# A change to a kernel

A Trainium2 kernel in Tile for eight cores. Each change is traced through the code before it is run; then its result is given, and at the end why.

## The inputs

From the reference program:

~~~python
D_MODEL = 2048
BATCH = 1
SEQ = 256
DEPTH = 1
HEAD_DIM = 128
ATTN_WIDTH = D_MODEL // 2
N_ATTN_HEADS = ATTN_WIDTH // HEAD_DIM
CONV_WIDTH = D_MODEL - ATTN_WIDTH
CONV_K = 3
IN_WIDTH = 3 * ATTN_WIDTH + 3 * CONV_WIDTH
D_FF = ((8 * D_MODEL // 3 + 255) // 256) * 256
N_MOD = 9
Q_BLOCK = 128
FFN_RES = 0.5
EPS = 1e-6
kernel_name = "hymba_stickbreak_shortconv_macaron_adaln"
_drawn_inputs = setup_float32
def setup_float32(seed: int = 0) -> dict:
    key = jax.random.key(0)
    ks = jax.random.split(key, 13)
    f32 = jnp.float32
    def nrm(k, shape, scale):
        return jax.random.normal(k, shape, f32) * scale
    return {
        "x": nrm(ks[0], (BATCH, SEQ, D_MODEL), 1.0),
        "c": nrm(ks[1], (BATCH, D_MODEL), 1.0),
        "w_ada": nrm(ks[2], (DEPTH, D_MODEL, N_MOD * D_MODEL), 0.5 * D_MODEL ** -0.5),
        "b_ada": nrm(ks[3], (DEPTH, N_MOD * D_MODEL), 0.02),
        "w1_gu": nrm(ks[4], (DEPTH, D_MODEL, 2 * D_FF), D_MODEL ** -0.5),
        "w1_down": nrm(ks[5], (DEPTH, D_FF, D_MODEL), D_FF ** -0.5),
        "w_in": nrm(ks[6], (DEPTH, D_MODEL, IN_WIDTH), D_MODEL ** -0.5),
        "q_norm_w": 1.0 + nrm(ks[7], (DEPTH, HEAD_DIM), 0.02),
        "k_norm_w": 1.0 + nrm(ks[8], (DEPTH, HEAD_DIM), 0.02),
        "conv_w": nrm(ks[9], (DEPTH, CONV_K, CONV_WIDTH), CONV_K ** -0.5),
        "w_out": nrm(ks[10], (DEPTH, D_MODEL, D_MODEL), D_MODEL ** -0.5),
        "w2_gu": nrm(ks[11], (DEPTH, D_MODEL, 2 * D_FF), D_MODEL ** -0.5),
        "w2_down": nrm(ks[12], (DEPTH, D_FF, D_MODEL), D_FF ** -0.5),
    }
def setup_float32(seed=0):
    import zlib
    import numpy as np
    out = dict(_drawn_inputs(seed))
    spreads = {}
    factors = {'q_norm_w': 28.813, 'k_norm_w': 25.244}
    for name, (base, spread) in spreads.items():
        noise = np.random.default_rng([zlib.crc32(name.encode()), seed]).standard_normal(out[name].shape)
        drawn = base * np.exp(spread * noise) if base else spread * noise
        out[name] = __import__('jax').numpy.asarray(drawn.astype(out[name].dtype))
    for name, factor in factors.items():
        out[name] = (out[name] * factor).astype(out[name].dtype)
    return out
def setup_inputs():
    return {k: jnp.asarray(v).astype(jnp.bfloat16) for k, v in setup_float32(0).items()}
~~~

## The kernel

This version passes the check below.

~~~python
from concourse import mybir, bass
BF = mybir.dt.bfloat16
F32 = mybir.dt.float32
ACT = mybir.ActivationFunctionType
ALU = mybir.AluOpType
ET = mybir.EngineType
EPS = 1e-6
D = 2048
FF = 704
QUEUE = 800000
def input_shard_spec():
    ax = ("core_a", "core_b", "hbm")
    return {"w1_down": (None, ax, None), "w2_down": (None, ax, None), "w_in": (None, None, "core_a")}
def kernel(tc, ins, outs):
    nc = tc.nc
    out = outs[0]
    pid = None
    issued = []
    def dma(out, in_):
        i = nc.sync.dma_start(out=out, in_=in_)
        size = max(out.nbytes(), 1 << 15)
        ahead = 0
        for j, n in reversed(issued):
            ahead += n
            if ahead > QUEUE:
                tc.add_manual_dep(i.ins, j.ins.name, mybir.DependencyInfo(mybir.DependencyClass.Sync, mybir.DependencyReason.DATA), reason="load queue")
                break
        issued.append((i, size))
        return i
    v, s, g, pe = nc.vector, nc.scalar, nc.gpsimd, nc.tensor
    with tc.sbuf_pool(name="sb", bufs=1) as sb, tc.psum_pool(name="pp", bufs=8) as pp:
        def ps(cols=512, dt=F32):
            return pp.tile([128, cols], dt, name="ps", tag="ps")
        def T(shape, dt, name, **kw):
            return sb.tile(shape, dt, name=name, **kw)
        r_ss = [T([128, 8, 2], F32, "r_ss0")]
        bufU = [T([128, 2048], BF, f"bufU{h}") for h in range(2)]
        bufP = [T([128, 2048], BF, f"bufP{h}") for h in range(2)]
        bufH = [T([128, 2080 - 16 * h], BF, f"bufH{h}") for h in range(2)]
        view = lambda b, f: b[:, 0:8 * f].rearrange("p (r f) -> p r f", r=8)
        r_h1 = [view(bufU[i], 256) for i in range(2)]
        r_fin = r_h1
        r_a1 = [view(bufP[h], 256) for h in range(2)]
        r_a2 = r_a1
        r_mx = r_a1
        r_h2 = [view(bufH[h], 260 - 2 * h) for h in range(2)]
        r_h3 = r_h2
        r_ss = [r[:] for r in r_ss]
        recvs = r_ss + [b[:] for b in bufU + bufP + bufH]
        w_gu = T([128, 16, 2, FF], BF, "w_gu")
        w_mx = T([128, 16, 128], BF, "w_mx")
        w_dn = T([128, 6, D], BF, "w_dn")
        w_in = T([128, 16, 768], BF, "w_in")
        w_out = T([128, 16, 256], BF, "w_out")
        ada = {}
        ORDER = [1, 0, 2, 4, 3, 5, 7, 6, 8]
        brow = T([128, 256], BF, "brow")
        xin = T([128, 2, 256], BF, "xin")
        cin = T([128, 16], BF, "cin")
        cw = T([128, 2, 3], BF, "cw")
        sel = T([128, 8], F32, "sel")
        isat = T([128, 1], F32, "isat")
        qkw = T([128, 2], BF, "qkw")
        def load_ada(k):
            m = ORDER[k]
            ada[k] = T([128, 16, 256], BF, f"ada{k}", tag=f"ada{k % 3}")
            for a in range(4):
                dma(out=ada[k][:, 4 * a:4 * a + 4, :], in_=ins["w_ada"][0].rearrange("(p k) n -> p k n", k=16)[:, 4 * a:4 * a + 4, bass.ds(pid * 256 + D * m, 256)])
        def load_gu(w):
            wv = w_gu[:].rearrange("p (r i) h f -> p i r h f", i=2)
            gv = w.rearrange("(r i p) n -> p i r n", p=128, i=2)
            for i in range(2):
                for q in range(4):
                    for hf in range(2):
                        if small:
                            small.pop(0)()
                        dma(out=wv[:, i, 2 * q:2 * q + 2, hf, :], in_=gv[:, i, 2 * q:2 * q + 2, bass.ds(pid * FF + 5632 * hf, FF)])
        def mix_gu():
            for q in range(2):
                for hf in range(2):
                    v.tensor_copy(w_mx[:, 8 * q:8 * q + 8, 64 * hf:64 * hf + 64], w_gu[:, 8 * q:8 * q + 8, hf, 640:704])
        def load_dn(w, c0=0):
            for c in range(c0, 5):
                for e in range(2):
                    dma(out=w_dn[:, c, 1024 * e:1024 * e + 1024], in_=w[128 * c:128 * c + 128, 1024 * e:1024 * e + 1024])
            dma(out=w_dn[64:128, 5, :], in_=w[640:704, :])
        def load_cw(a):
            dma(out=cw[:, a, :], in_=ins["conv_w"][0].rearrange("k n -> n k")[bass.ds((pid & 3) * 256 + 128 * a, 128), :])
        small = [
            lambda: None,
            lambda: None,
            lambda: None,
            lambda: None,
            lambda: load_cw(0),
            lambda: load_cw(1),
            lambda: dma(out=qkw[:, 0:1], in_=ins["q_norm_w"].rearrange("o n -> n o")),
            lambda: dma(out=qkw[:, 1:2], in_=ins["k_norm_w"].rearrange("o n -> n o")),
            lambda: dma(out=isat[:], in_=sel[:, bass.ds(pid, 1)]),
        ]
        v.memset(brow[:], 0.0)
        v.memset(sel[:, 0:4], 1.0)
        v.memset(sel[:, 4:8], 0.0)
        v.memset(w_dn[0:64, 5, :], 0.0)
        for e in range(2):
            dma(out=w_dn[:, 0, 1024 * e:1024 * e + 1024], in_=ins["w1_down"][0, 0:128, 1024 * e:1024 * e + 1024])
        dma(out=cin[:], in_=ins["c"][0].rearrange("(p k) -> p k", k=16))
        pid = nc.sync.partition_id()
        dma(out=xin[:], in_=ins["x"][0].rearrange("(h p) n -> p h n", p=128)[:, :, bass.ds(pid * 256, 256)])
        load_ada(0)
        dma(out=brow[0:9, :], in_=ins["b_ada"][0].rearrange("(m n) -> m n", m=9)[:, bass.ds(pid * 256, 256)])
        load_ada(1)
        load_gu(ins["w1_gu"][0])
        load_dn(ins["w1_down"][0], 1)
        load_ada(2)
        def load_in():
            inv = ins["w_in"][0].rearrange("(k p) n -> p k n", p=128)
            for ty in range(3):
                for a in range(4):
                    dma(out=w_in[:, 4 * a:4 * a + 4, 256 * ty:256 * ty + 256], in_=inv[:, 4 * a:4 * a + 4, bass.ds((pid & 3) * 256 + 1024 * ty, 256)])
        def load_out():
            for a in range(4):
                dma(out=w_out[:, 4 * a:4 * a + 4, :], in_=ins["w_out"][0].rearrange("(k p) n -> p k n", p=128)[:, 4 * a:4 * a + 4, bass.ds(pid * 256, 256)])
        ident = T([128, 128], BF, "ident")
        identF = T([128, 128], F32, "identF")
        oneD = T([128, 128], BF, "oneD")
        onesF = T([128, 128], F32, "onesF")
        ones1 = T([128, 1], BF, "ones1")
        nhalf = T([128, 4], F32, "nhalf")
        maskM = T([128, 128], BF, "maskM")
        zer = T([128, 257], F32, "zer")
        s.preload_act_table(ACT.Silu)
        g.memset(identF[:], 0.0)
        g.affine_select(out=identF[:], in_=identF[:], compare_op=ALU.not_equal, fill=1.0, base=0, pattern=[[-1, 128]], channel_multiplier=1)
        g.memset(maskM[:], 0.0)
        g.affine_select(out=maskM[:], in_=maskM[:], compare_op=ALU.is_gt, fill=-1e30, base=0, pattern=[[-1, 128]], channel_multiplier=1)
        v.tensor_copy(ident[:], identF[:])
        v.memset(onesF[:], 1.0)
        v.memset(ones1[:], 1.0)
        v.memset(oneD[:], 1.0 / 128)
        v.memset(nhalf[:], -0.5)
        v.memset(zer[:], 0.0)
        v.memset(zer[:, 0:1], 1.0)
        with tc.collective(replica_groups=[list(range(8))], shared_outs=recvs, sems=24) as cc:
            semi = [0]
            def bcast(dst, src, a2a=False):
                sem = cc.sems[semi[0]]
                semi[0] += 1
                kw = dict(rearrange="R p S f -> S p R f") if a2a else dict(repeat="R p f -> S p R f")
                n = cc.remote_dma_broadcast_einops(dst, src[:], remote_sem=sem, **kw)
                return lambda: cc.wait_inc(sem, n, acquire=[dst])
            with tc.manual_schedule(engines={ET.PE, ET.SP, ET.Activation, ET.DVE, ET.Pool}):
                body(nc, tc, ins, out, locals())
def body(nc, tc, ins, out, L):
    v, s, g, pe = nc.vector, nc.scalar, nc.gpsimd, nc.tensor
    T, ps, bcast = L["T"], L["ps"], L["bcast"]
    ident, identF, oneD, onesF, ones1, nhalf, maskM, zer = (L[k] for k in ("ident", "identF", "oneD", "onesF", "ones1", "nhalf", "maskM", "zer"))
    w_gu, w_mx, w_dn, w_in, w_out, ada, ORDER, brow = (L[k] for k in ("w_gu", "w_mx", "w_dn", "w_in", "w_out", "ada", "ORDER", "brow"))
    xin, cin, cw, qkw, isat = (L[k] for k in ("xin", "cin", "cw", "qkw", "isat"))
    r_ss, r_h1, r_a1, r_h2, r_mx, r_h3, r_a2, r_fin = (L[k] for k in ("r_ss", "r_h1", "r_a1", "r_h2", "r_mx", "r_h3", "r_a2", "r_fin"))
    mm = pe.matmul
    load_ada, load_in, load_out, load_gu, load_dn = (L[k] for k in ("load_ada", "load_in", "load_out", "load_gu", "load_dn"))
    mix_gu = L["mix_gu"]
    cact = T([128, 16], BF, "cact")
    s.activation(cact[:], cin[:], ACT.Silu)
    def warm(n):
        p = ps()
        for _ in range(n):
            mm(p[:], lhsT=oneD[:], rhs=oneD[:].unsqueeze(1).to_broadcast([128, 4, 128]), start=True, stop=True)
    mod = {}
    def mods(k):
        m = ORDER[k]
        p = ps(2)
        for i in range(2):
            for kk in range(16):
                mm(p[:, i:i + 1], lhsT=ada[k][:, kk, 128 * i:128 * i + 128], rhs=cact[:, kk:kk + 1], start=(kk == 0), stop=False)
            mm(p[:, i:i + 1], lhsT=brow[:, 128 * i:128 * i + 128], rhs=ident[:, m:m + 1], start=False, stop=True)
        t = T([128, 2], F32, f"mod{m}")
        if m in (1, 4, 7):
            v.tensor_scalar(t[:], p[:], 1.0, None, ALU.add)
        elif m in (2, 8):
            v.tensor_scalar(t[:], p[:], 0.5, None, ALU.mult)
        else:
            v.tensor_copy(t[:], p[:])
        mod[m] = t
    X0 = T([128, 2, 256], F32, "X0", tag="Xa")
    X1 = T([128, 2, 256], F32, "X1")
    pt = ps(512, BF)
    for i in range(2):
        for h in range(2):
            pe.transpose(pt[:, 256 * i + 128 * h:256 * i + 128 * h + 128], xin[:, h, 128 * i:128 * i + 128], ident[:])
    v.tensor_copy(X0[:].rearrange("p i t -> p (i t)"), pt[:])
    def ssq_sq(k, X, halves):
        t0, t1 = 128 * halves[0], 128 * halves[-1] + 128
        sq = T([128, 2, t1 - t0], BF, f"sq{k}", tag="sq", bufs=1)
        s.activation(sq[:], X[:, :, t0:t1], ACT.Square, scale=D ** -0.5)
        return sq
    def ssq_mm(sq, dst, split=False):
        n = sq.shape[-1] // 128
        p = ps(2)
        for a in range(n):
            for i in range(2):
                mm(p[:, a:a + 1], lhsT=sq[:, i, 128 * a:128 * a + 128], rhs=ones1[:], start=(i == 0), stop=(i == 1))
        if split:
            v.tensor_scalar(dst[:, 0:1], p[:, 0:1], EPS / 8, None, ALU.add)
            v.scalar_tensor_tensor(dst[:, 1:2], p[:, 0:1], EPS / 8, dst[:, 0:1], ALU.add, ALU.subtract)
        else:
            v.tensor_scalar(dst, p[:, 0:n], EPS / 8, None, ALU.add)
    def norm_recv(k, src, split=False):
        n = 1 if split else src.shape[-1]
        ms = T([128, n], F32, f"ms{k}")
        if split:
            v.tensor_reduce(ms[:], src, mybir.AxisListType.XY, ALU.add)
        else:
            v.tensor_reduce(ms[:], src.rearrange("p r n -> p n r"), mybir.AxisListType.X, ALU.add)
        r = T([128, n], F32, f"r{k}")
        g.tensor_tensor(r[:], ms[:], nhalf[:, 0:n], ALU.pow)
        p = ps(256)
        for a in range(n):
            dg = T([128, 128], F32, f"dg{k}_{a}", tag=f"dg{a}")
            v.tensor_scalar(dg[:], identF[:], r[:, a:a + 1], None, ALU.mult)
            mm(p[:, 128 * a:128 * a + 128], lhsT=onesF[:], rhs=dg[:], start=True, stop=True)
        return p
    def norm_bc(k, h):
        p = norm_recv(k, r_h2[h][:, :, 258 - 2 * h:260 - 2 * h], True)
        rs = T([128, 128], F32, f"rs{k}", tag=f"rs{(k - 1) % 2}")
        s.activation(rs[:], p[:, 0:128], ACT.Copy)
        return rs
    def h_send(k, h, X, sc, sh, dst, fill=lambda: None):
        n = 129 - h
        hb = T([128, 2 * n + 2], BF, f"hb{k}", tag=f"hb{h}")
        hv = hb[:, 0:2 * n].rearrange("p (i t) -> p i t", i=2)
        x = X[:, :, 128 * h:128 * h + 128]
        sq = ssq_sq(k, X, [h])
        if h == 0:
            v.tensor_copy(hv[:, :, 128:129], sh[:].rearrange("p (i o) -> p i o", o=1))
        s.activation(hv[:, 0, 0:128], x[:, 0, :], ACT.Copy, scale=sc[:, 0:1])
        v.tensor_scalar(hv[:, 1, 0:128], x[:, 1, :], sc[:, 1:2], None, ALU.mult)
        fill()
        ssq_mm(sq, hb[:, 2 * n:2 * n + 2], True)
        return bcast(dst, hb)
    def hk(buf, h, kc):
        n = 129 - h
        return buf[h][:, kc // 2, n * (kc % 2):n * (kc % 2) + n]
    ss0 = T([128, 2], F32, "ss0")
    ssq_mm(ssq_sq(0, X0, [0, 1]), ss0[:])
    w = bcast(r_ss[0], ss0)
    mods(0)
    load_ada(3)
    w()
    R = norm_recv(0, r_ss[0])
    xr = T([128, 2, 256], F32, "xr", tag="P")
    for i in range(2):
        v.tensor_tensor(xr[:, i, :], X0[:, i, :], R[:], ALU.mult)
    mods(1)
    load_ada(4)
    load_in()
    hb1 = T([128, 2, 256], BF, "hb1")
    s.activation(hb1[:, 0, :], xr[:, 0, :], ACT.Identity, scale=mod[1][:, 0:1], bias=mod[0][:, 0:1])
    v.tensor_scalar(hb1[:, 1, :], xr[:, 1, :], mod[1][:, 1:2], mod[0][:, 1:2], ALU.mult, ALU.add)
    h1w = [bcast(r_h1[i], hb1[:, i, :]) for i in range(2)]
    pg = [ps() for _ in range(6)]
    warm(8)
    for i in range(2):
        h1w[i]()
        for r in range(8):
            kc = 2 * r + i
            rhs = r_h1[i][:, r, :]
            last = kc == 15
            for c in range(5):
                for hf in range(2):
                    mm(pg[c][:, 256 * hf:256 * hf + 256], lhsT=w_gu[:, kc, hf, 128 * c:128 * c + 128], rhs=rhs,
                       start=(kc == 0 and hf == 0), stop=last, skip_group_check=True)
    mix_gu()
    for kc in range(16):
        mm(pg[5][:, 0:256], lhsT=w_mx[:, kc, :], rhs=r_h1[kc % 2][:, kc // 2, :], start=(kc == 0), stop=(kc == 15))
    act = T([128, 6, 256], BF, "act")
    v.memset(act[0:64, 5, :], 0.0)
    def glu(gp, up, dst, lo=0, src_lo=None):
        n = dst.shape[-1]
        sg = T([128, 256], F32, "sg", tag="sg", bufs=2)
        s.activation(sg[lo:128, 0:n], gp, ACT.Silu)
        v.tensor_tensor(dst, sg[lo:128, 0:n], up, ALU.mult)
    for c in range(5):
        glu(pg[c][:, 0:256], pg[c][:, 256:512], act[:, c, :])
    glu(pg[5][0:64, 0:256], pg[5][64:128, 0:256], act[64:128, 5, :], lo=64)
    load_out()
    dsrc = [T([128, 8, 256], BF, f"dsrc{h}") for h in range(2)]
    pq = {}
    def down_q(h, q, blocks=(0, 1, 2, 3)):
        if 0 in blocks:
            pq[h, q] = ps()
        p = pq[h, q]
        for b in blocks:
            kc = 4 * q + b
            for c in range(6):
                mm(p[:, 128 * b:128 * b + 128], lhsT=w_dn[:, c, 128 * kc:128 * kc + 128], rhs=act[:, c, 128 * h:128 * h + 128], start=(c == 0), stop=(c == 5))
        if 3 not in blocks:
            return
        o = dsrc[h][:, 2 * q:2 * q + 2, :].rearrange("p s f -> p (s f)")
        if q % 2:
            s.activation(o, p[:], ACT.Copy)
        else:
            v.tensor_copy(o, p[:])
    def sum8(recv, wait):
        wait()
        p = ps(256)
        for r in range(8):
            mm(p[:], lhsT=ident[:], rhs=recv[:, r, :], start=(r == 0), stop=(r == 7))
        return p
    def resid(X, p, gain, Xp, h):
        for i in range(2):
            v.scalar_tensor_tensor(X[:, i, 128 * h:128 * h + 128], p[:, 128 * i:128 * i + 128], gain[:, i:i + 1], Xp[:, i, 128 * h:128 * h + 128], ALU.mult, ALU.add)
    s.preload_act_table(ACT.Sigmoid)
    h2w, ssw = [None, None], [None, None]
    def mid(h, w):
        p = sum8(r_a1[h], w)
        resid(X1, p, mod[2], X0, h)
    def pay(h, fill=lambda: None):
        h2w[h] = h_send(1 + h, h, X1, mod[4], mod[3], r_h2[h], fill)
    cvg = T([128, 1], F32, "cvg")
    g.tensor_scalar(cvg[:], isat[:], -1.0, 1.0, ALU.mult, ALU.add)
    cwf = T([128, 2, 3], F32, "cwf")
    g.tensor_scalar(cwf[:], cw[:], cvg[:], None, ALU.mult)
    qkf = T([128, 1], F32, "qkf")
    g.tensor_tensor(qkf[:], qkw[:, 0:1], qkw[:, 1:2], ALU.mult)
    g.tensor_scalar(qkf[:], qkf[:], 128 ** -0.5, -1.0, ALU.mult, ALU.add)
    g.tensor_scalar(qkf[:], qkf[:], isat[:], 1.0, ALU.mult, ALU.add)
    cu = T([128, 2, 258], BF, "cu")
    g.memset(cu[:, :, 0:2], 0.0)
    cdiag = T([128, 3, 2, 128], BF, "cdiag")
    for k in range(3):
        for a in range(2):
            v.tensor_scalar(cdiag[:, k, a, :], ident[:], cwf[:, a, k:k + 1], None, ALU.mult)
    kT = T([128, 2, 256], BF, "kT")
    vS = T([128, 2, 256], BF, "vS")
    p_ = T([128, 2, 258], F32, "p_")
    P = T([128, 2, 258], F32, "P")
    shw = T([128, 3, 2], F32, "shw")
    shq = T([128, 2], F32, "shq")
    st = [dict(), dict()]
    def proj(h, slot, blocks=(0, 1)):
        if slot == 0:
            h2w[h]()
        n = 129 - h
        if 0 in blocks:
            st[h][slot] = ps()
        p = st[h][slot]
        for a in blocks:
            for kc in range(16):
                mm(p[:, n * a:n * a + n], lhsT=w_in[:, kc, 256 * slot + 128 * a:256 * slot + 128 * a + 128], rhs=hk(r_h2, h, kc), start=(kc == 0), stop=(kc == 15))
    def ev(h, slot):
        d = st[h]
        n = 129 - h
        pv = d[slot][:, 0:2 * n].rearrange("p (a t) -> p a t", a=2)
        if h == 0:
            v.tensor_copy(shw[:, slot, :].rearrange("p (a o) -> p a o", o=1), pv[:, :, 128:129])
            if slot == 0:
                v.tensor_scalar(shq[:], shw[:, 0, :], qkf[:], None, ALU.mult)
        t = T([128, 2, 128], F32, f"t{h}{slot}", tag=f"t{slot}")
        v.tensor_tensor(t[:], pv[:, :, 0:128], d["R"][:].unsqueeze(1).to_broadcast([128, 2, 128]), ALU.mult)
        if slot == 0:
            qT = T([128, 2, 128], BF, f"qT{h}")
            sq = T([128, 2, 128], BF, f"sqq{h}", tag="sqq")
            for a in range(2):
                s.activation(sq[:, a, :], t[:, a, :], ACT.Square, bias=shw[:, 0, a:a + 1])
            for a in range(2):
                s.activation(qT[:, a, :], t[:, a, :], ACT.Identity, scale=qkf[:], bias=shq[:, a:a + 1])
            d.update(qT=qT, sqq=sq)
        elif slot == 1:
            kk = T([128, 2, 128], F32, f"kk{h}", tag="kk")
            sq = T([128, 2, 128], BF, f"sqk{h}", tag="sqk")
            for a in range(2):
                s.activation(sq[:, a, :], t[:, a, :], ACT.Square, bias=shw[:, 1, a:a + 1])
            for a in range(2):
                v.tensor_scalar(kk[:, a, :], t[:, a, :], shw[:, 1, a:a + 1], None, ALU.add)
            d.update(kk=kk, sqk=sq)
        else:
            vT = T([128, 2, 128], BF, f"vT{h}")
            for a in range(2):
                s.activation(vT[:, a, :], t[:, a, :], ACT.Identity, bias=shw[:, 2, a:a + 1])
            d.update(vT=vT)
            v.tensor_tensor(cu[:, :, 2 + 128 * h:130 + 128 * h], d["kk"][:], vT[:], ALU.mult)
    def qn1(h):
        d = st[h]
        p = ps(4)
        for e, sq in enumerate((d["sqq"], d["sqk"])):
            for a in range(2):
                mm(p[:, 2 * e + a:2 * e + a + 1], lhsT=sq[:, a, :], rhs=oneD[:, 0:1], start=True, stop=True)
        ms = T([128, 4], F32, f"msk{h}")
        v.tensor_scalar(ms[:], p[:, 0:4], EPS, None, ALU.add)
        rq = T([128, 6], F32, f"rq{h}")
        g.tensor_tensor(rq[:, 0:4], ms[:], nhalf[:, 0:4], ALU.pow)
        g.tensor_scalar(rq[:, 4:6], rq[:, 0:2], -1.0, None, ALU.mult)
        d.update(rq=rq)
    def qn2(h):
        d = st[h]
        p = ps(256)
        for a in range(2):
            dg = T([128, 128], F32, f"dgk{h}{a}", tag=f"dg{a}")
            v.tensor_scalar(dg[:], identF[:], d["rq"][:, 2 + a:3 + a], None, ALU.mult)
            mm(p[:, 128 * a:128 * a + 128], lhsT=onesF[:], rhs=dg[:], start=True, stop=True)
        v.tensor_tensor(kT[:, :, 128 * h:128 * h + 128], d["kk"][:], p[:].rearrange("p (a t) -> p a t", a=2), ALU.mult)
    def vtr(h):
        d = st[h]
        p = ps(256, BF)
        for a in range(2):
            pe.transpose(p[:, 128 * a:128 * a + 128], d["vT"][:, a, :], ident[:])
        s.activation(vS[:, :, 128 * h:128 * h + 128], p[:].rearrange("p (a t) -> p a t", a=2), ACT.Copy)
    def zz(h):
        d = st[h]
        N = 128 * (h + 1)
        z = ps()
        sg = T([128, 2, 256], F32, f"sz{h}", tag="sz")
        at = T([128, 2, 256], BF, f"at{h}", tag="at")
        g.memset(p_[:, :, N:N + 1], 0.0)
        for a in range(2):
            mm(z[:, 256 * a + N - 128:256 * a + N], lhsT=ident[:], rhs=maskM[:], start=(a == 0), stop=False, skip_group_check=True)
            mm(z[:, 256 * a:256 * a + N], lhsT=d["qT"][:, a, :], rhs=kT[:, a, 0:N], start=False, stop=True, skip_group_check=True)
        for a in range(2):
            zv = z[:, 256 * a:256 * a + N]
            s.activation(p_[:, a, 0:N], zv, ACT.Sigmoid, scale=d["rq"][:, 4 + a:5 + a])
            s.activation(sg[:, a, 0:N], zv, ACT.Sigmoid, scale=d["rq"][:, a:a + 1])
            v.tensor_tensor_scan(P[:, a, 1:N + 1][:, ::-1], p_[:, a, 1:N + 1][:, ::-1], zer[:, 0:N], 0.0, ALU.mult, ALU.add)
            v.tensor_tensor(at[:, a, 0:N], sg[:, a, 0:N], P[:, a, 1:N + 1], ALU.mult)
        d.update(at=at)
    def conv(h):
        d = st[h]
        p = ps(256)
        for a in range(2):
            for k in range(3):
                mm(p[:, 128 * a:128 * a + 128], lhsT=cdiag[:, k, a, :], rhs=cu[:, a, k + 128 * h:k + 128 + 128 * h], start=(k == 0), stop=(k == 2))
        y = T([128, 256], F32, f"y{h}", tag="y")
        v.tensor_tensor(y[:], p[:], d["qT"][:].rearrange("p a t -> p (a t)"), ALU.mult)
        d.update(y=y)
    def aT(h):
        d = st[h]
        pa = ps(512, BF)
        for a in range(2):
            for b in range(h + 1):
                pe.transpose(pa[:, 256 * a + 128 * b:256 * a + 128 * b + 128], d["at"][:, a, 128 * b:128 * b + 128], ident[:])
        t_ = T([128, 2, 256], BF, f"aT{h}", tag="aT")
        N = 128 * (h + 1)
        pv = pa[:].rearrange("p (a s) -> p a s", a=2)
        s.activation(t_[:, 0, 0:N], pv[:, 0, 0:N], ACT.Copy)
        v.tensor_copy(t_[:, 1, 0:N], pv[:, 1, 0:N])
        d.update(aT=t_)
    def av(h):
        d = st[h]
        po = ps(256)
        for a in range(2):
            for b in range(h + 1):
                mm(po[:, 128 * a:128 * a + 128], lhsT=vS[:, a, 128 * b:128 * b + 128], rhs=d["aT"][:, a, 128 * b:128 * b + 128], start=(b == 0), stop=(b == h))
        ob = T([128, 256], BF, f"ob{h}")
        v.scalar_tensor_tensor(ob[:], po[:], isat[:], d["y"][:], ALU.mult, ALU.add)
        d["w"] = bcast(r_mx[h], ob)
    h3w, ss3 = [None, None], [None, None]
    X2 = T([128, 2, 256], F32, "X2", tag="Xa")
    def outp(h):
        st[h]["w"]()
        p = ps(256)
        for i in range(2):
            for kc in range(16):
                mm(p[:, 128 * i:128 * i + 128], lhsT=w_out[:, kc, 128 * i:128 * i + 128], rhs=r_mx[h][:, kc // 2, 128 * (kc % 2):128 * (kc % 2) + 128], start=(kc == 0), stop=(kc == 15))
        resid(X2, p, mod[5], X1, h)
    def pay3(h, fill=lambda: None):
        h3w[h] = h_send(3 + h, h, X2, mod[7], mod[6], r_h3[h], fill)
    for q in range(4):
        down_q(0, q)
    wA = bcast(r_a1[0], dsrc[0], a2a=True)
    mods(2)
    load_ada(5)
    down_q(1, 0)
    down_q(1, 1)
    mods(3)
    load_ada(6)
    mid(0, wA)
    mods(4)
    load_ada(7)
    load_gu(ins["w2_gu"][0])
    pay(0, lambda: down_q(1, 2, (0, 1)))
    down_q(1, 2, (2, 3))
    down_q(1, 3)
    wB = bcast(r_a1[1], dsrc[1], a2a=True)
    warm(3)
    proj(0, 0)
    st[0]["R"] = norm_bc(1, 0)
    ev(0, 0)
    proj(0, 1)
    ev(0, 1)
    mid(1, wB)
    pay(1, lambda: (qn1(0), proj(0, 2, (0,))))
    proj(0, 2, (1,))
    qn2(0)
    ev(0, 2)
    zz(0)
    vtr(0)
    conv(0)
    warm(3)
    proj(1, 0)
    st[1]["R"] = norm_bc(2, 1)
    aT(0)
    ev(1, 0)
    proj(1, 1, (0,))
    av(0)
    proj(1, 1, (1,))
    ev(1, 1)
    mods(5)
    load_ada(8)
    load_dn(ins["w2_down"][0])
    proj(1, 2, (0,))
    qn1(1)
    proj(1, 2, (1,))
    outp(0)
    qn2(1)
    ev(1, 2)
    mods(6)
    mods(7)
    pay3(0, lambda: vtr(1))
    zz(1)
    s.preload_act_table(ACT.Silu)
    conv(1)
    warm(2)
    aT(1)
    av(1)
    act2 = act
    shg = T([128, 11], F32, "shg")
    late = T([128, 6144], F32, "late", tag="w_in")
    pgs = [None, None]
    rs3 = [None, None]
    def blk(h, j):
        n, per = 129 - h, 3 + h
        return pgs[h][j // per], n * (j % per)
    def up2(h, ki):
        kc = 2 * (ki % 8) + ki // 8
        n = 129 - h
        if ki == 0:
            h3w[h]()
            pgs[h] = [ps() for _ in range(4 - h)]
        for j in range(10):
            p, o = blk(h, j)
            mm(p[:, o:o + n], lhsT=w_gu[:, kc, j % 2, 128 * (j // 2):128 * (j // 2) + 128], rhs=hk(r_h3, h, kc),
               start=(ki == 0 and o == 0), stop=(ki == 15), skip_group_check=True)
    def up2_mix(h):
        n = 129 - h
        p, o = blk(h, 10)
        for kc in range(16):
            mm(p[:, o:o + n], lhsT=w_mx[:, kc, :], rhs=hk(r_h3, h, kc), start=(kc == 0 and o == 0), stop=(kc == 15), skip_group_check=True)
    def glu2(h):
        n, per = 129 - h, 3 + h
        rs = rs3[h]
        tt = late[:, 1536 * h:1536 * h + 1408].rearrange("p (j t) -> p j t", t=128)
        done = 0
        for q in range(4 - h):
            m = min(per, 11 - per * q)
            pv = pgs[h][q][:, 0:n * m].rearrange("p (j t) -> p j t", t=n)
            if h == 0:
                v.tensor_copy(shg[:, per * q:per * q + m].rearrange("p (j o) -> p j o", o=1), pv[:, :, 128:129])
            v.tensor_tensor(tt[:, per * q:per * q + m, :], pv[:, :, 0:128], rs[:].unsqueeze(1).to_broadcast([128, m, 128]), ALU.mult)
            while done < 6 and (2 * done + 1 if done < 5 else 10) < per * q + m:
                c = done
                done += 1
                jg, ju = (2 * c, 2 * c + 1) if c < 5 else (10, 10)
                lo = 0 if c < 5 else 64
                hi = 128 if c < 5 else 64
                sg = T([128, 256], F32, "sg", tag="sg", bufs=2)
                s.activation(sg[lo:128, 0:128], tt[0:hi, jg, :], ACT.Silu, bias=shg[0:hi, jg:jg + 1])
                v.scalar_tensor_tensor(act2[lo:128, c, 128 * h:128 * h + 128], tt[lo:128, ju, :], shg[lo:128, ju:ju + 1], sg[lo:128, 0:128], ALU.add, ALU.mult)
    LAG = 8
    for k in range(16 + LAG):
        if k < 16:
            up2(0, k)
        if k == 1:
            rs3[0] = norm_bc(3, 0)
        if k == 3:
            outp(1)
        if k == 4:
            pay3(1)
        if k >= LAG:
            up2(1, k - LAG)
        if k == 14:
            rs3[1] = norm_bc(4, 1)
        if k == 11:
            mods(8)
            pG = ps(256)
            for i in range(2):
                dg = T([128, 128], F32, f"dgg{i}", tag=f"dg{i}")
                v.tensor_scalar(dg[:], identF[:], mod[8][:, i:i + 1], None, ALU.mult)
                mm(pG[:, 128 * i:128 * i + 128], lhsT=onesF[:], rhs=dg[:], start=True, stop=True)
            G3 = late[:, 3072:3328]
            s.activation(G3, pG[:], ACT.Copy)
            X2t = late[:, 4096:4608].rearrange("p (h f) -> p h f", h=2)
            for h in range(2):
                px = ps(256)
                for i in range(2):
                    mm(px[:, 128 * i:128 * i + 128], lhsT=X2[:, i, 128 * h:128 * h + 128], rhs=identF[:], start=True, stop=True)
                s.activation(X2t[:, h, :], px[:], ACT.Copy)
        if k == 15:
            mix_gu()
            up2_mix(0)
            glu2(0)
    up2_mix(1)
    glu2(1)
    dw = []
    for h in range(2):
        pd = [ps() for _ in range(4)]
        for c in range(6):
            for n in range(4):
                mm(pd[n][:], lhsT=act2[:, c, 128 * h:128 * h + 128], rhs=w_dn[:, c, 512 * n:512 * n + 512], start=(c == 0), stop=(c == 5))
        for n in range(4):
            o = dsrc[h][:, 2 * n:2 * n + 2, :].rearrange("p s f -> p (s f)")
            if n % 2:
                s.activation(o, pd[n][:], ACT.Copy)
            else:
                v.tensor_copy(o, pd[n][:])
        dw.append(bcast(r_a2[h], dsrc[h], a2a=True))
    fw = []
    for h in range(2):
        p = sum8(r_a2[h], dw[h])
        t = late[:, 3328 + 256 * h:3584 + 256 * h]
        v.tensor_tensor(t, p[:], G3, ALU.mult)
        fo = T([128, 256], BF, f"fo{h}")
        v.tensor_tensor(fo[:], t, X2t[:, h, :], ALU.add)
        fw.append(bcast(r_fin[h], fo))
    for h in range(2):
        fw[h]()
        nc.sync.dma_start(out=out[0, 128 * h:128 * h + 128, :], in_=r_fin[h].rearrange("p r f -> p (r f)"))
~~~

## The check

Each version is built for the chip and then run in the instruction-level simulator with its race detector on. The run must end, and the outputs must be finite and agree with the reference within bounds. A version can fail by a data race, a semaphore race, a deadlock, NaN or inf, wrong values, a read of memory that it has not written, or a refusal by the build. The simulator fills memory that was never written with NaN and refuses most reads of bytes that still belong to an earlier tile. Tile gives a tile its slot at its first write; tiles of one tag take their slots in the order in which the code first writes them, while other ready work may be reordered; a deadlock over slots is found when the kernel is built. The race detector takes semaphore waits and drains, with what follows from them, as order. Queue order serves between TensorE's matmuls and transposes, except in the row-tile case below; on another engine it does not order a compute instruction's write after an earlier compute instruction's read, whatever the distance. It also counts as data races, when nothing orders them, two engines on one PSUM bank and 32-partition quadrant, reads included; two matmuls from different row tiles of one tiling mode into one bank and quadrant; and two Pool instructions in which different Q7 cores both read or both write the same 16 partitions, the cores being counted from each operand's start partition. A wait on an engine's compute instruction covers its earlier compute instructions. Most reads of SBUF or PSUM bytes last written under another tensor's name are refused, padding included.

## Change 1, to the kernel above

~~~diff
--- before.py
+++ after.py
@@ -283,7 +283,6 @@
     for c in range(5):
         glu(pg[c][:, 0:256], pg[c][:, 256:512], act[:, c, :])
     glu(pg[5][0:64, 0:256], pg[5][64:128, 0:256], act[64:128, 5, :], lo=64)
-    load_out()
     dsrc = [T([128, 8, 256], BF, f"dsrc{h}") for h in range(2)]
     pq = {}
     def down_q(h, q, blocks=(0, 1, 2, 3)):
@@ -406,23 +405,35 @@
         for a in range(2):
             pe.transpose(p[:, 128 * a:128 * a + 128], d["vT"][:, a, :], ident[:])
         s.activation(vS[:, :, 128 * h:128 * h + 128], p[:].rearrange("p (a t) -> p a t", a=2), ACT.Copy)
-    def zz(h):
+    def zz1(h):
         d = st[h]
         N = 128 * (h + 1)
         z = ps()
-        sg = T([128, 2, 256], F32, f"sz{h}", tag="sz")
-        at = T([128, 2, 256], BF, f"at{h}", tag="at")
+        d.update(z=z)
+        d.update(sg=T([128, 2, 256], F32, f"sz{h}", tag="sz"), at=T([128, 2, 256], BF, f"at{h}", tag="at"))
         g.memset(p_[:, :, N:N + 1], 0.0)
         for a in range(2):
             mm(z[:, 256 * a + N - 128:256 * a + N], lhsT=ident[:], rhs=maskM[:], start=(a == 0), stop=False, skip_group_check=True)
             mm(z[:, 256 * a:256 * a + N], lhsT=d["qT"][:, a, :], rhs=kT[:, a, 0:N], start=False, stop=True, skip_group_check=True)
-        for a in range(2):
-            zv = z[:, 256 * a:256 * a + N]
-            s.activation(p_[:, a, 0:N], zv, ACT.Sigmoid, scale=d["rq"][:, 4 + a:5 + a])
-            s.activation(sg[:, a, 0:N], zv, ACT.Sigmoid, scale=d["rq"][:, a:a + 1])
-            v.tensor_tensor_scan(P[:, a, 1:N + 1][:, ::-1], p_[:, a, 1:N + 1][:, ::-1], zer[:, 0:N], 0.0, ALU.mult, ALU.add)
-            v.tensor_tensor(at[:, a, 0:N], sg[:, a, 0:N], P[:, a, 1:N + 1], ALU.mult)
-        d.update(at=at)
+    def zz2(h, a):
+        d = st[h]
+        N = 128 * (h + 1)
+        zv = d["z"][:, 256 * a:256 * a + N]
+        s.activation(p_[:, a, 0:N], zv, ACT.Sigmoid, scale=d["rq"][:, 4 + a:5 + a])
+        s.activation(d["sg"][:, a, 0:N], zv, ACT.Sigmoid, scale=d["rq"][:, a:a + 1])
+    def zz3(h, a):
+        N = 128 * (h + 1)
+        v.tensor_tensor_scan(P[:, a, 1:N + 1][:, ::-1], p_[:, a, 1:N + 1][:, ::-1], zer[:, 0:N], 0.0, ALU.mult, ALU.add)
+    def zz4(h, a):
+        d = st[h]
+        N = 128 * (h + 1)
+        v.tensor_tensor(d["at"][:, a, 0:N], d["sg"][:, a, 0:N], P[:, a, 1:N + 1], ALU.mult)
+    def zz(h):
+        zz1(h)
+        for a in range(2):
+            zz2(h, a)
+            zz3(h, a)
+            zz4(h, a)
     def conv(h):
         d = st[h]
         p = ps(256)
@@ -455,13 +466,15 @@
         d["w"] = bcast(r_mx[h], ob)
     h3w, ss3 = [None, None], [None, None]
     X2 = T([128, 2, 256], F32, "X2", tag="Xa")
-    def outp(h):
-        st[h]["w"]()
-        p = ps(256)
-        for i in range(2):
-            for kc in range(16):
-                mm(p[:, 128 * i:128 * i + 128], lhsT=w_out[:, kc, 128 * i:128 * i + 128], rhs=r_mx[h][:, kc // 2, 128 * (kc % 2):128 * (kc % 2) + 128], start=(kc == 0), stop=(kc == 15))
-        resid(X2, p, mod[5], X1, h)
+    po = {}
+    def outp(h, i):
+        if i == 0:
+            st[h]["w"]()
+            po[h] = ps(256)
+        for kc in range(16):
+            mm(po[h][:, 128 * i:128 * i + 128], lhsT=w_out[:, kc, 128 * i:128 * i + 128], rhs=r_mx[h][:, kc // 2, 128 * (kc % 2):128 * (kc % 2) + 128], start=(kc == 0), stop=(kc == 15))
+    def x2(h, i):
+        v.scalar_tensor_tensor(X2[:, i, 128 * h:128 * h + 128], po[h][:, 128 * i:128 * i + 128], mod[5][:, i:i + 1], X1[:, i, 128 * h:128 * h + 128], ALU.mult, ALU.add)
     def pay3(h, fill=lambda: None):
         h3w[h] = h_send(3 + h, h, X2, mod[7], mod[6], r_h3[h], fill)
     for q in range(4):
@@ -476,7 +489,10 @@
     mid(0, wA)
     mods(4)
     load_ada(7)
+    load_out()
     load_gu(ins["w2_gu"][0])
+    load_ada(8)
+    load_dn(ins["w2_down"][0])
     pay(0, lambda: down_q(1, 2, (0, 1)))
     down_q(1, 2, (2, 3))
     down_q(1, 3)
@@ -495,7 +511,8 @@
     zz(0)
     vtr(0)
     conv(0)
-    warm(3)
+    mods(5)
+    warm(2)
     proj(1, 0)
     st[1]["R"] = norm_bc(2, 1)
     aT(0)
@@ -504,24 +521,30 @@
     av(0)
     proj(1, 1, (1,))
     ev(1, 1)
-    mods(5)
-    load_ada(8)
-    load_dn(ins["w2_down"][0])
+    mods(6)
     proj(1, 2, (0,))
     qn1(1)
     proj(1, 2, (1,))
-    outp(0)
+    mods(7)
     qn2(1)
     ev(1, 2)
-    mods(6)
-    mods(7)
+    outp(0, 0)
+    x2(0, 0)
+    zz1(1)
+    zz2(1, 0)
+    zz3(1, 0)
+    zz4(1, 0)
+    outp(0, 1)
+    x2(0, 1)
     pay3(0, lambda: vtr(1))
-    zz(1)
-    s.preload_act_table(ACT.Silu)
+    zz2(1, 1)
+    zz3(1, 1)
+    zz4(1, 1)
     conv(1)
-    warm(2)
+    warm(4)
     aT(1)
     av(1)
+    s.preload_act_table(ACT.Silu)
     act2 = act
     shg = T([128, 11], F32, "shg")
     late = T([128, 6144], F32, "late", tag="w_in")
@@ -571,16 +594,38 @@
             up2(0, k)
         if k == 1:
             rs3[0] = norm_bc(3, 0)
-        if k == 3:
-            outp(1)
         if k == 4:
+            outp(1, 0)
+            x2(1, 0)
+            outp(1, 1)
+            x2(1, 1)
+        if k == 5:
             pay3(1)
         if k >= LAG:
             up2(1, k - LAG)
-        if k == 14:
+        if k == 13:
             rs3[1] = norm_bc(4, 1)
         if k == 11:
-            mods(8)
+            X2t = late[:, 4096:4608].rearrange("p (h f) -> p h f", h=2)
+            px = ps()
+            for h in range(2):
+                for i in range(2):
+                    o = 256 * h + 128 * i
+                    mm(px[:, o:o + 128], lhsT=X2[:, i, 128 * h:128 * h + 128], rhs=identF[:], start=True, stop=True)
+            s.activation(X2t.rearrange("p h f -> p (h f)"), px[:], ACT.Copy)
+        if k == 15:
+            mix_gu()
+            up2_mix(0)
+            glu2(0)
+    up2_mix(1)
+    mods(8)
+    glu2(1)
+    dw = []
+    pd = [ps() for _ in range(4)]
+    for c in range(6):
+        for n in range(4):
+            mm(pd[n][:], lhsT=act2[:, c, 0:128], rhs=w_dn[:, c, 512 * n:512 * n + 512], start=(c == 0), stop=(c == 5))
+        if c == 2:
             pG = ps(256)
             for i in range(2):
                 dg = T([128, 128], F32, f"dgg{i}", tag=f"dg{i}")
@@ -588,31 +633,27 @@
                 mm(pG[:, 128 * i:128 * i + 128], lhsT=onesF[:], rhs=dg[:], start=True, stop=True)
             G3 = late[:, 3072:3328]
             s.activation(G3, pG[:], ACT.Copy)
-            X2t = late[:, 4096:4608].rearrange("p (h f) -> p h f", h=2)
-            for h in range(2):
-                px = ps(256)
-                for i in range(2):
-                    mm(px[:, 128 * i:128 * i + 128], lhsT=X2[:, i, 128 * h:128 * h + 128], rhs=identF[:], start=True, stop=True)
-                s.activation(X2t[:, h, :], px[:], ACT.Copy)
-        if k == 15:
-            mix_gu()
-            up2_mix(0)
-            glu2(0)
-    up2_mix(1)
-    glu2(1)
-    dw = []
-    for h in range(2):
-        pd = [ps() for _ in range(4)]
+    for n in range(4):
+        o = dsrc[0][:, 2 * n:2 * n + 2, :].rearrange("p s f -> p (s f)")
+        if n % 2:
+            s.activation(o, pd[n][:], ACT.Copy)
+        else:
+            v.tensor_copy(o, pd[n][:])
+    dw.append(bcast(r_a2[0], dsrc[0], a2a=True))
+    for n in range(4):
+        p = ps()
         for c in range(6):
-            for n in range(4):
-                mm(pd[n][:], lhsT=act2[:, c, 128 * h:128 * h + 128], rhs=w_dn[:, c, 512 * n:512 * n + 512], start=(c == 0), stop=(c == 5))
-        for n in range(4):
-            o = dsrc[h][:, 2 * n:2 * n + 2, :].rearrange("p s f -> p (s f)")
+            mm(p[:], lhsT=act2[:, c, 128:256], rhs=w_dn[:, c, 512 * n:512 * n + 512], start=(c == 0), stop=(c == 5))
+        if n < 3:
+            o = dsrc[1][:, 2 * n:2 * n + 2, :].rearrange("p s f -> p (s f)")
             if n % 2:
-                s.activation(o, pd[n][:], ACT.Copy)
+                s.activation(o, p[:], ACT.Copy)
             else:
-                v.tensor_copy(o, pd[n][:])
-        dw.append(bcast(r_a2[h], dsrc[h], a2a=True))
+                v.tensor_copy(o, p[:])
+        else:
+            s.activation(dsrc[1][:, 6, :], p[:, 0:256], ACT.Copy)
+            v.tensor_copy(dsrc[1][:, 7, :], p[:, 256:512])
+    dw.append(bcast(r_a2[1], dsrc[1], a2a=True))
     fw = []
     for h in range(2):
         p = sum8(r_a2[h], dw[h])
~~~

### Trace

1. Hunks in order.
 - `load_out()` removed after the first glu (w_out, SP queue).
 - `zz` split into `zz1`..`zz4` (z bank, `sz`/`at` tags, p_, P); `zz(h)` recomposed from them.
 - `outp` split per i with `po[h]`; `x2(h, i)` replaces `resid` (X2, mod[5], X1).
 - After `mods(4)`: `load_out()`, `load_gu(w2)`, then `load_ada(8)` and `load_dn(w2_down)` moved up before `pay(0, ...)` (w_out, w_gu, tag ada2, w_dn).
 - `mods(5)`, `mods(6)`, `mods(7)` moved; old `load_ada(8)`/`load_dn` removed; attention interleaved; preload of Silu moved after `av(1)`.
 - Loop: `outp(1, ·)` at k=4, `pay3(1)` at 5, norm at 13, one `px` bank at 11; `mods(8)` after `up2_mix(1)`; pG at c==2; second down loop takes a bank per n.

2. `load_out()` move. Its only reader is `outp`, first called at `outp(0, 0)`, far later. The write still precedes the read in the code, and w_out has no other writer. Closed.

3. The split of zz. `d.update(z=z)`, `sg` and `at` are stored in zz1 before zz2 and zz4 use them. For h=1, N=256: zz1 memsets `p_[:, :, 256:257]`; zz2(1, a) writes p_[a, 0:256]; zz3 scans columns 1..256 reversed, starting from the zero at 256, where `zer[:, 0:1]` is 1.0; zz4 multiplies. P[a, 1:257] is written before zz4 reads it. Each a has its own slices, so the interleaving with outp and pay3 leaves the values alone. Closed.

4. `load_ada(8)` in its new place. ada tiles carry `tag=f"ada{k % 3}"` in a pool with bufs=1, so three slots. Tag ada2 serves k=2, 5, 8. In order: `mods(2)`, `load_ada(5)` (ada2 freed by mods(2)), `mods(3)`, `load_ada(6)` (ada0 freed by mods(3)), `mods(4)`, `load_ada(7)` (ada1 freed by mods(4)). Then `load_ada(8)` needs ada2, now held by ada[5]. The reader of ada[5] is `mods(5)`, which the new code writes after `conv(0)`. The slot is released only after all accessors of ada[5], so the SP queue must stop at the first DMA of load_ada(8) until mods(5) has run on TensorE. Before the change, mods(5) came directly ahead of load_ada(8).

5. Question: does anything TensorE must do before mods(5) depend on what SP issues after that point? The next line is `load_dn(ins["w2_down"][0])`, which issues `dma(out=w_dn[:, c, ...])` for c=0..4, both halves, and w_dn[64:128, 5, :]. w_dn is one tile, `T([128, 6, D], BF, "w_dn")`, with no second allocation under another name, so these DMAs are plain overwrites of the same tile.

6. First-FFN readers of w_dn after that line: `pay(0, lambda: down_q(1, 2, (0, 1)))`, then `down_q(1, 2, (2, 3))` and `down_q(1, 3)`. Each runs `lhsT=w_dn[:, c, 128 * kc:...]` for c=0..5; for q=2, b=0, kc=8 and columns 1024:1152. The DMA with e=1 writes columns 1024:2048 of each c. In code order the write stands before the read, so the tracked dependency makes these matmuls wait for the w2_down load. Already done are down_q(0, 0..3), down_q(1, 0) and down_q(1, 1); half 1's q=2 and q=3 remain and want w1_down.

7. Two consequences follow. In values: output columns 1024:2048 of the first FFN for tokens 128..255 would be computed from w2_down. In ordering: TensorE at down_q(1, 2) waits for load_dn; load_dn is behind load_ada(8) on SP; load_ada(8) waits for mods(5); mods(5) is behind down_q(1, 2) on TensorE.

8. Could either queue step around this? `tc.manual_schedule(engines={ET.PE, ET.SP, ...})` lists both engines, so their order is the written one. Moreover the load queue adds explicit edges: each ada DMA is 128·4·256·2 = 262144 bytes, and each load_dn DMA with c<5 is 128·1024·2 = 262144. For the first load_dn DMA, `ahead` over the four ada8 DMAs is 262144, 524288, 786432, 1048576; the fourth exceeds QUEUE=800000, so a Sync edge runs from ada8's a=0 DMA to load_dn's first. Thus even a reordered SP could not issue load_dn before load_ada(8). Nor can mods(5) be moved ahead of down_q on TensorE. The cycle closes whichever engine issues the remote broadcasts, which the printed lines do not show.

9. Remaining places. `x2(0, 0)` needs mod[5], now produced after conv(0): fine. mods(6) and mods(7) precede pay3(0): fine. X2 shares tag Xa with X0, whose last read is in mid(1), earlier: fine.

10. PSUM in the loop: pgs[0] takes 4 and pgs[1] takes 3 from k=8, and px at k=11 and the norm at k=13 each use the eighth. mods(8) uses that eighth bank after the norm is copied out. pd's 4 banks use those freed by glu2(0), and pG takes a free one. The second loop's banks come after readers already written. No slot cycle there.

11. `late` is first written at k=11 (X2t, 4096:4608), after w_in's last reads in proj(1, 2). G3 at 3072:3328 is written before sum8's product reads it. px is 512 fp32, one full bank, copied by one ScalarE instruction, which the Trainium skill's PSUM page allows it to read. No fault.

12. Weighing: the wait cycle load_ada(8) → mods(5) → down_q(1, 2) → load_dn → load_ada(8) exists on every schedule, and it is met at the build, ahead of any value. The wrong w_dn content in half 1 would be the second fault but would never be reached. The forecast is a deadlock over the ada2 slot.

Verdict before the run: it deadlocks (chance of passing: 2 in 100).

### Result

The version deadlocked.

~~~text
concourse.bass_interp.DeadlockException: Deadlock detected!
Tile ada8_899 (needed by I-900, InstDMACopy from kernel.py::20) is waiting for a slot of tag 'ada2' of pool 'sb' (bufs=1); all of that tag's slots are held by ada5_726.
If the tiles on a line above must be live at the same time, raise bufs= for their tag or give some of them another tag.
Core 0, ins I-901, InstDMACopy from kernel.py::20 deadlocked waiting for instruction I-900, InstDMACopy from kernel.py::20 to start in instruction I-901
Core 0, ins I-902, InstDMACopy from kernel.py::20 deadlocked waiting for instruction I-901, InstDMACopy from kernel.py::20 to start in instruction I-902
Core 0, ins I-907, InstDMACopy from kernel.py::20 deadlocked waiting for instruction I-903, InstDMACopy from kernels/tile_own_e8674d2983b
~~~

## Trying a fix

Step 7 found this cycle: I-900, the first `load_ada(8)` copy, wants ada2 from ada5_726; I-901 and I-902 follow it, and I-907 waits for I-903 before the message is cut. `load_dn` must follow `down_q(1, 3)`, and `load_ada(8)` must follow `mods(5)`.

~~~diff
--- before.py
+++ after.py
@@ -492,10 +492,9 @@
     load_out()
     load_gu(ins["w2_gu"][0])
-    load_ada(8)
-    load_dn(ins["w2_down"][0])
     pay(0, lambda: down_q(1, 2, (0, 1)))
     down_q(1, 2, (2, 3))
     down_q(1, 3)
     wB = bcast(r_a1[1], dsrc[1], a2a=True)
+    load_dn(ins["w2_down"][0])
     warm(3)
     proj(0, 0)
@@ -513,4 +512,5 @@
     conv(0)
     mods(5)
+    load_ada(8)
     warm(2)
     proj(1, 0)
~~~

Both loads now stand after the last readers of what they overwrite, so their waits point backwards and the first FFN keeps w1_down throughout. Both still stand earlier than in the passing kernel. PSUM peaks at eight banks, with seven in `pgs` and one passing user at k=11 and k=13; `late` keeps its size. The regrouped attention and tail were hidden by the deadlock and remain the main risk, though their slot order and remote rewrites recount cleanly. Chance of passing: 88 in 100.

The patched version passed the check.

The pass confirms that the cycle is gone; the patched version was not run on a chip. The patch cures the fault and gives up only the hoist of both loads above `pay(0, ...)`. "`load_ada(8)` must follow `mods(5)`" is more than the printed code shows: once `load_dn` follows `down_q(1, 3)`, no printed line makes `mods(5)` wait for `load_ada(8)`, though the engine that issues the remote broadcasts is not printed. No run tested that hunk alone.

## Why change 1 failed

Tile frees a slot only after every accessor of its tile, and a read written after an overwrite waits for it; both rules come from Tile. Where the engines keep the written order, as `manual_schedule` makes TensorE and SP do here, a load hoisted above the slot's last reader is safe only while neither that reader nor anything ahead of it waits for the queue behind the load. The kernel before the change wrote both loads directly after `mods(5)`, itself behind the last first-FFN `down_q`.

On a chip. The build stops while the instructions are being ordered, so no program exists and nothing reaches a chip.

The trace in hindsight. Steps 4 to 8 decided it, and their numbers hold when recounted: 262144 bytes per ada DMA, 1048576 over four, and kc=8 giving columns 1024:1152. Step 8's claim that the engines listed in `manual_schedule` keep the written order rests on builder behaviour that is not printed. The failing result settles the slot wait on ada5 but prints no TensorE link; the pass agrees with the traced loop. The second fault, w2_down read for half 1's columns 1024:2048, was never run, and the patched version lacks it because `load_dn` follows `down_q(1, 3)`.

To carry over. When a prefetch into a rotating tag or a reused weight tile is hoisted, check that every remaining reader of the old weights still stands ahead of the load in the code, and that neither the last reader of the slot's previous tile nor anything ahead of it waits for the queue behind the load.
